# A change to a kernel

A Trainium2 kernel in raw Bass. Each change is traced through the code before it is run; then its result is given, and at the end why.

## The inputs

From the reference program:

~~~python
D_MODEL = 1024
BATCH = 1
SEQ = 256
DEPTH = 1
DEC_BATCH = 8
DEC_SEQ = 1
PAST_LEN = 2048
PAGE_SIZE = 128
D_RNN = D_MODEL
RNN_HEADS = 16
RNN_BLOCK = D_RNN // RNN_HEADS
CONV_W = 4
RG_C = 8.0
SSD_EXPAND = 2
D_INNER = SSD_EXPAND * D_MODEL
SSD_HEAD_DIM = 64
SSD_HEADS = D_INNER // SSD_HEAD_DIM
SSD_GROUPS = 4
HEADS_PER_GROUP = SSD_HEADS // SSD_GROUPS
D_STATE = 128
SSD_CONV_DIM = D_INNER + 2 * SSD_GROUPS * D_STATE
CHUNK = 128
N_EXPERTS = 32
TOP_K = 4
D_EXPERT = D_MODEL
SWIGLU_LIMIT = 7.0
SWIGLU_ALPHA = 1.702
EXPERT_BLOCK = 128
EPS = 1e-6
IN_SPLITS = (D_RNN,
             2 * D_RNN,
             2 * D_RNN + D_INNER,
             2 * D_RNN + D_INNER + SSD_CONV_DIM,
             2 * D_RNN + D_INNER + SSD_CONV_DIM + SSD_HEADS,
             2 * D_RNN + D_INNER + SSD_CONV_DIM + SSD_HEADS + D_MODEL)
N_IN = IN_SPLITS[-1] + D_MODEL
kernel_name = 'hybrid_rglru_ssd_moe_step'
~~~

The reference program's inputs, by name, type and shape:

~~~text
x_prompt: float32 [1, 256, 1024]
x_sample: float32 [8, 1, 1024]
state_lru_conv: float32 [1, 8, 3, 1024]
state_lru_h: float32 [1, 8, 1024]
state_ssd_conv: float32 [1, 8, 3, 3072]
state_ssd: float32 [1, 8, 32, 64, 128]
norm_mix: float32 [1, 1024]
w_in: float32 [1, 1024, 9248]
conv_lru_w: float32 [1, 4, 1024]
conv_lru_b: float32 [1, 1024]
w_rg: float32 [1, 16, 64, 64]
b_rg: float32 [1, 16, 64]
w_ig: float32 [1, 16, 64, 64]
b_ig: float32 [1, 16, 64]
lam: float32 [1, 1024]
w_proj_a: float32 [1, 1024, 1024]
conv_ssd_w: float32 [1, 4, 3072]
conv_ssd_b: float32 [1, 3072]
dt_bias: float32 [1, 32]
a_log: float32 [1, 32]
d_skip: float32 [1, 32]
ssd_norm: float32 [1, 2048]
w_proj_b: float32 [1, 2048, 1024]
w_out: float32 [1, 1024, 1024]
norm_ffn: float32 [1, 1024]
w_router: float32 [1, 1024, 32]
b_router: float32 [1, 32]
w_gate_up: float32 [1, 32, 1024, 2048]
b_gate_up: float32 [1, 32, 2048]
w_down: float32 [1, 32, 1024, 1024]
b_down: float32 [1, 32, 1024]
norm_final: float32 [1024]
~~~

## The kernel

This version passes the check below. Parts that the changes do not touch are left out, as marked.

~~~python
from contextlib import ExitStack
import concourse.bass as bass
from concourse import mybir
from concourse.alu_op_type import AluOpType as ALU
ACT = mybir.ActivationFunctionType
F32 = mybir.dt.float32
U32 = mybir.dt.uint32
I32 = mybir.dt.int32
AXX = mybir.AxisListType.X
P = 128
D = 1024
KT = D // P
TP = 256
TS = 8
# ... lines 15 to 22 left out
E, TOPK, SLOTS = 32, 4, 64
MAXP = -(-NT // SLOTS)
# ... lines 25 to 33 left out
FILLED = sum(map(len, FILL))
SLOT = 2048
NSLOT = 12
BIG = 4 * SLOT
HALF = BIG // 2
PLACES = 5
PAIR = 2 * SLOTS
PAIRS = E // 2
UNITS = 6
SPLIT = range(3, 11)
HALVES = [sum(n % PLACES == q for n in (*SPLIT, 93)) for q in range(PLACES)]
LAPS = [len(range(q, PAIRS * UNITS, PLACES)) for q in range(PLACES)]
WARM = 14
def build(nc, a):
    with ExitStack() as ctx:
        def sb(name, shape, dt=F32):
            return ctx.enter_context(nc.sbuf_tensor(name, shape, dt))
        def sem(name):
            return ctx.enter_context(nc.semaphore(name))
# ... lines 53 to 60 left out
        before = sb("before", [P, P])
# ... lines 62 to 67 left out
        e_no = sb("e_no", [P, E])
# ... lines 69 to 74 left out
        LOW = Z * NT + P
        unit = [ring[:, BIG:2 * BIG], conv_t[:, 0:BIG], ring[:, 2 * BIG:3 * BIG], ring[:, 0:BIG], plain_t[:, LOW:LOW + BIG]]
# ... lines 77 to 143 left out
        xt = plain_t[:, 0:D].rearrange("p (k s) -> p k s", k=KT)
# ... lines 145 to 150 left out
        rows_out = [u_tok[0], u_tok[1], plain_t[:, 0:D]]
# ... lines 152 to 172 left out
        mark, gates_e = scratch(3, E), scratch(3, E)
# ... lines 174 to 176 left out
        ssq, ssq_h = scratch(3), scratch(3, 2)
# ... lines 178 to 181 left out
        n_ffn_x = small[:, 704:712]
# ... lines 183 to 186 left out
        ROWS = (P, P, TS)
# ... lines 188 to 191 left out
        ps = [ctx.enter_context(nc.psum_tensor(f"bank{i}", [P, 512], F32)) for i in range(8)]
# ... lines 193 to 204 left out
        index = {name: n for n, (name, _) in enumerate(uses)}
        assert len(index) == len(uses)
        nth = {name: sum(w == who for _, w in uses[:index[name]]) for name, who in uses}
        def bank(name):
            return ps[2 + index[name] % 6]
# ... lines 210 to 218 left out
        names = """a_ready y_half y_half_copied left_scaled out_left ac_stored acc2_emptied acc_emptied acc_ready bc_stored bias_loaded router_set branch_gated down_bias_loaded cdec_exp
            cdec_ready comb_emptied comb_filled conv_done conv_step da_exp dec_exp dec_in diag_ready
            dskip_loaded dskip_spread dt_exp dt_z ex_set fin_filled final_loaded fs_stored0 fs_stored1
            g1_ready ga_ready gated_ready gates_exp gates_in gates_loaded gates_set gates_zeroed u1_ready h_ready
# ... lines 223 to 229 stand in the diff
        S = {name: sem(name) for name in names}
        st_loaded, st_stored = [sem(f"st_loaded{i}") for i in range(4)], [sem(f"st_stored{i}") for i in range(4)]
        place = [(2, 1), (0, 1), (1, 1), (0, 2), (2, 2), (3, 1), (1, 2), (0, 3)]
        m_spread, c_spread = [sem(f"m_spread{i}") for i in range(2)], [sem(f"c_spread{i}") for i in range(2)]
        x_loaded = [sem(f"x_loaded{t}") for t in range(3)]
        bc_landed = [sem(f"bc_landed{i}") for i in range(2)]
        p_comb = [ps[6], ps[7], ps[4], ps[5]]
# ... lines 237 to 243 stand in the diff
        landed = [sem(f"stream_landed{i}") for i in range(4)]
        unit_landed = [sem(f"unit_landed{i}") for i in range(PLACES)]
        half_landed = [sem(f"half_landed{i}") for i in range(PLACES)]
        columns_landed = [sem(f"columns_landed{i}") for i in range(2)]
# ... lines 248 to 250 left out
            def link(ins):
                count[0] += 1
                ins.then_inc(step, 1)
                eng.wait_ge(step, count[0])
# ... lines 255 to 259 left out
        def _(sp):
            sp.dma_start(x_rows[:, 0, :], a["x_prompt"][0, 0:P, :]).then_inc(x_loaded[0], 16)
            sp.dma_start(x_rows[0:TS, 2, :], a["x_sample"][:, 0, :]).then_inc(x_loaded[2], 16)
            for name, r, n in (("lam", 56, 8), ("ssd_norm", 64, 16)):
                sp.dma_start(rows_b[r:r + n, :], a[name].rearrange("o (t c) -> (o t) c", c=P)).then_inc(S["vec_loaded"], 16)
            for name, r in (("b_rg", 40), ("b_ig", 48)):
                sp.dma_start(rows_b[r:r + 8, :].rearrange("t (h j) -> t h j", h=2),
                              a[name][0].rearrange("(t h) j -> t h j", h=2)).then_inc(S["vec_loaded"], 16)
            sp.dma_start(dsk[0:16, :], a["d_skip"][0].rearrange("(t h) -> t h", h=2)).then_inc(S["dskip_loaded"], 16)
            w_in = a["w_in"][0].rearrange("(k p) c -> p k c", p=P)
            def load_small():
# ... lines 271 to 276 left out
                for w, name in enumerate(("w_rg", "w_ig")):
# ... lines 278 to 283 left out
            for col in W_COL:
                if col == W_COL[1]:
                    load_small()
                for s in range(4):
                    if free_at[s]:
                        sp.wait_ge(S["acc_ready"], free_at[s])
                    sp.dma_start(stream[s].rearrange("p (k c) -> p k c", k=KT),
                                 w_in[:, :, col + 256 * s:col + 256 * s + 256]).then_inc(landed[s], 16)
# ... lines 292 to 294 left out
            def unit_of(j, c):
                if c < 4:
                    return w_gu[2 * j + c // 2, 4 * P * (c % 2):4 * P * (c % 2) + 4 * P, :].rearrange("(p s) n -> p s n", s=4)
                return w_dn[2 * j + c - 4, :, :].rearrange("(p s) n -> p s n", s=8)
            def load_unit(j, c, n):
                sp.dma_start(unit[n], unit_of(j, c).rearrange("p s n -> p (s n)")).then_inc(unit_landed[n], 16)
            def load_half(j, c, n, h, landed):
# ... lines 302 to 307 stand in the diff
            for w, k in ((a["w_proj_a"], KT), (a["w_proj_b"], 2 * KT), (a["w_out"], KT)):
                width = SLOT // k
                wv = w[0].rearrange("(k p) c -> p k c", p=P)
                for c in range(D // width):
                    s = c % 4
                    sp.wait_ge(S["acc_ready"], free_at[s])
                    sp.dma_start(stream[s].rearrange("p (k c) -> p k c", k=k),
                                 wv[:, :, c * width:(c + 1) * width]).then_inc(landed[s], 16)
# ... lines 316 to 326 left out
            load_half(0, 4, 4, 0, unit_landed[4])
# ... lines 328 to 330 left out
            load_half(0, 3, 3, 0, unit_landed[3])
            sp.wait_ge(S["acc_ready"], 96)
            load_half(0, 3, 3, 1, half_landed[3])
            load_half(0, 4, 4, 1, half_landed[4])
            def load_pair(p, m, q, first=0, split=(), final=False):
                j = PLACES * m + q
                for c in range(first, UNITS):
                    n = (q + c) % PLACES
                    used = 2 * UNITS * PAIRS * p + 2 * UNITS * j + 2 * (c - PLACES)
                    if c in split or final and c == 3:
                        for h in range(2):
                            sp.wait_ge(S["w_used"], used + 1 + h)
                            second = half_landed[n]
                            load_half(j, c, n, h, second if h else unit_landed[n])
                        continue
                    sp.wait_ge(S["w_used"], used + 2)
                    if final and c >= 4:
                        load_half(j, c, n, 0, unit_landed[n])
                    else:
                        load_unit(j, c, n)
                if final:
                    for h in range(2):
# ... lines 353 to 359 stand in the diff
                with sp.Fori(1, PAIRS // PLACES) as m:
                    for q in range(PLACES):
                        load_pair(p, m, q)
                load_pair(p, PAIRS // PLACES, 0, final=True)
            load_pairs(0)
            sp.wait_ge(S["passes_ready"], 1)
            n_passes = sp.value_load(passes[TS - 1:TS, 0:1], min_val=1, max_val=MAXP)
            with sp.If(n_passes > 1):
                with sp.Fori(1, n_passes) as p:
                    sp.wait_ge(S["w_used"], 2 * UNITS * PAIRS * p)
                    for c in range(3):
                        load_unit(0, c, c)
                    load_half(0, 3, 3, 0, unit_landed[3])
                    load_half(0, 3, 3, 1, half_landed[3])
# ... lines 374 to 384 stand in the diff
        @block.gpsimd
        def _(pool):
            link = linker(pool, pool_step)
# ... lines 388 to 400 left out
            nc.gpsimd.iota(e_no[:, :], pattern=[[1, E]], base=0, channel_multiplier=0,
# ... lines 402 to 408 left out
            def store_state(i):
                pool.wait_ge(S["st_done"], i + 1)
# ... lines 411 to 422 left out
            def spread(dst, c, g, landed):
                nc.gpsimd.dma_start(dst, ac_dram[HPG * g:HPG * g + HPG, CHUNK * c:CHUNK * c + CHUNK].unsqueeze(0)
                                    .to_broadcast([P, HPG, CHUNK])).then_inc(landed, 16)
            def load_bc(half):
                for g in range(GROUPS):
                    src = bc_dram[4 * half:4 * half + 4, :].rearrange("b (w g n) -> g b w n", w=2, g=GROUPS)[g]
                    nc.gpsimd.dma_start(bc[half][32 * g:32 * g + 32], src.unsqueeze(0).to_broadcast([32, 4, 2, NS])).then_inc(bc_landed[half], 16)
# ... lines 430 to 476 left out
                    wait_stored(i - 1)
                    load_state(i + 3)
            pool.wait_ge(S["ys_out"], 16)
# ... lines 480 to 489 stand in the diff
            rows = [("conv_ssd_w", 0, 96, "o j (t c) -> (o j t) c"), ("conv_ssd_b", 96, 24, "o (t c) -> (o t) c")]
            for name, r, n, pat in rows:
                act.dma_start(rows_a[r:r + n, :], a[name].rearrange(pat, c=P)).then_inc(S["vec_loaded"], 16)
            rows = [("conv_lru_w", 0, 32, "o j (t c) -> (o j t) c"), ("conv_lru_b", 32, 8, "o (t c) -> (o t) c"),
                    ("norm_ffn", 80, 8, "o (t c) -> (o t) c"), ("norm_mix", 88, 8, "o (t c) -> (o t) c")]
            for name, r, n, pat in rows:
                act.dma_start(rows_b[r:r + n, :], a[name].rearrange(pat, c=P)).then_inc(S["vec_loaded"], 16)
# ... lines 497 to 499 left out
            act.wait_ge(S["ssq0_set"], 1)
            nc.scalar.activation(x_sq[1], x_rows[:, 1, :], ACT.Square, accum_out=ssq0[:, 1:2]).then_inc(S["sq0_ready"], 1)
# ... lines 502 to 509 left out
            def take_tiles(first, end):
                for t in range(first, end):
                    act.wait_ge(S["acc_ready"], t + 1)
                    if t < NCONV:
                        nc.scalar.copy(cin[:, t, HIST:HIST + TP], ps[t % 2][:, 0:TP])
                        nc.scalar.copy(cin[:, t, S_IN + HIST * TS:CIN], ps[t % 2][:, TP:NT]).then_inc(S["acc_emptied"], 1)
                    elif t < NCONV + NPLAIN:
                        to = t - NCONV if t < 56 else (t - 56 + GB if t < 64 else t - 64 + GA)
                        nc.scalar.copy(plain[:, to, :], ps[t % 2][:, 0:NT]).then_inc(S["acc_emptied"], 1)
                    else:
                        nc.scalar.copy(xnT[:, t - NCONV - NPLAIN, :], ps[t % 2][:, 0:NT]).then_inc(S["acc_emptied"], 1)
            take_tiles(0, 4)
            act.wait_ge(S["lam_abs"], 1)
            nc.scalar.activation(lt[1], lt[1], ACT.Exp, scale=-1.0).then_inc(S["lam_exp"], 1)
# ... lines 524 to 527 left out
            nc.scalar.activation(dtw[1], dtw[1], ACT.Exp, scale=-1.0).then_inc(S["dt_exp"], 1)
# ... lines 529 to 533 left out
            act.wait_ge(S["wdec_in"], 1)
            nc.scalar.activation(wdec, wdec, ACT.Exp).then_inc(S["wdec_exp"], 1)
# ... lines 536 to 575 left out
            ins.then_inc(S["u_ready"], 1)
            act.wait_ge(S["u_ready"], 1)
# ... lines 578 to 633 left out
            first = 48 + FILLED
# ... lines 635 to 659 left out
            nc.scalar.activation(y_rms, b[0:GROUPS, 0:NT], ACT.Sqrt, bias=eps_col[0:GROUPS, :], scale=4.0 / 2048).then_inc(emptied["s"], 1)
# ... lines 661 to 664 left out
            act.dma_start(b_router, a["b_router"].to_broadcast([P, E])).then_inc(S["router_loaded"], 16)
            for n in range(4):
                act.dma_start(bias_rows[E * n:E * n + E, :], a["b_gate_up"][0][:, D * (n % 2):D * (n % 2) + D]).then_inc(S["bias_loaded"], 16)
            act.dma_start(n_ffn_x.rearrange("p (u s) -> p u s", u=2),
# ... lines 669 to 672 left out
            act.dma_start(y_out[0:E, :], a["b_down"][0]).then_inc(S["down_bias_loaded"], 16)
            def square_u(t, h):
                act.wait_ge(S["u_filled"], 3 * h + t + 1)
                nc.scalar.activation(u_junk[t][h][0:ROWS[t], :], p_u[t][h][0:ROWS[t], :], ACT.Square,
                                     accum_out=ssq_h[0:ROWS[t], t, h:h + 1]).then_inc(S["usq_ready"], 1)
            def root_u(t):
                act.wait_ge(S["part_ready"], t + 1)
                act.wait_ge(S["usq_ready"], 4 + t)
                nc.scalar.activation(ssq[0:ROWS[t], t:t + 1], ssq_h[0:ROWS[t], t, 1:2], ACT.Sqrt, bias=ssq_p[0:ROWS[t], t:t + 1],
                                     scale=1.0 / D).then_inc(S["urms_ready"], 1)
# ... lines 683 to 687 left out
            for h in range(2):
                for t, n in enumerate(ROWS):
                    act.wait_ge(S["rstd_ready"], t + 1)
                    scaled = u_tok[t][0:n, 512 * h:512 * h + 512] if t < 2 else us[32 * h:32 * h + n, :]
                    nc.scalar.activation(scaled.rearrange("n (s p) -> n s p", s=4),
                                         p_u[t][h][0:n, :].rearrange("n (p s) -> n s p", s=4), ACT.Copy,
                                         scale=rstd_u[0:n, t:t + 1]).then_inc(S["u_taken"], 1)
            def take_right(i, bank):
                act.wait_ge(S["xt_filled"], 2 * i + 2)
# ... lines 697 to 702 stand in the diff
            def take_hidden(m, to, bank=p_ht):
# ... lines 704 to 714 stand in the diff
            act.wait_ge(S["passes_ready"], 1)
# ... lines 716 to 726 stand in the diff
                squash(2 * i + 1, g_last if final else p_gu[1][0][:, :])
                if final:
                    take_hidden(2 * i + 1, ht_last, p_ht_last)
                    nc.scalar.activation(rstd_u[:, 0:1], ones[:, 0:1], ACT.Sqrt)
# ... lines 731 to 733 left out
                def take_y(x):
                    act.wait_ge(S["w_used"], 2 * UNITS * i + 10 + 2 * x)
                    for h in range(2):
                        ins = nc.scalar.copy(y_out[SLOTS * x:SLOTS * x + SLOTS, 512 * h:512 * h + 512], p_y[x][SLOTS * h:SLOTS * h + SLOTS, :])
                    return ins
                act.wait_ge(S["w_used"], 2 * UNITS * i + 10)
                take_hidden(2 * i + 1, ht)
                take_y(0)
                take_right(i + 1, p_xt[1])
# ... lines 743 to 749 stand in the diff
                with act.Fori(0, (PAIRS - 4) // 4) as q:
                    for n in range(4):
                        take_pair(p, 4 * q + 3 + n)
                take_pair(p, PAIRS - 1, final=True)
            def square_rows(t, h):
                n = ROWS[t]
                act.wait_ge(S["fin_filled"], 6 * n_passes + (3 * h + t))
                nc.scalar.activation(squares[0:n, t, 512 * h:512 * h + 512], p_rows[t][h][0:n, :],
                                     ACT.Square, accum_out=ssq_h[0:n, t, h:h + 1]).then_inc(S["usq_ready"], 1)
            def root_rows(t):
                n = ROWS[t]
                act.wait_ge(S["part_ready"], 4 + t)
                act.wait_ge(S["usq_ready"], 10 + t)
                nc.scalar.activation(ssq[0:n, t:t + 1], ssq_h[0:n, t, 1:2], ACT.Sqrt, bias=ssq_p[0:n, t:t + 1],
                                     scale=1.0 / D).then_inc(S["urms_ready"], 1)
# ... lines 765 to 769 left out
            act.wait_ge(S["rstd_ready"], 6)
            act.wait_ge(S["left_scaled"], 3)
            nc.scalar.activation(rows_out[2][0:TS, 0:512], rows_out[2][0:TS, 0:512], ACT.Copy,
                                 scale=ssq[0:TS, 2:3]).then_inc(S["last_left"], 1)
        @block.tensor
        def _(pe):
            pe.wait_ge(S["ident_set"], 1)
            def turn(out, src, k):
                return nc.tensor.transpose(out, src, ident[0:k, 0:k])
# ... lines 779 to 791 left out
            pe.wait_ge(S["vec_loaded"], 160)
            b = open_bank("vec")
            turn(b[:, 0:120], rows_a[0:120, :], 120)
            turn(b[:, 128:224], rows_b[0:96, :], 96).then_inc(filled, 1)
# ... lines 796 to 803 left out
            def in_tile(g, t):
                slot, m = t // 2, t % 2
                if m == 0:
                    pe.wait_ge(landed[slot], 16 * g + 16)
                first = isinstance(g, int) and g == t == 0
# ... lines 809 to 836 left out
            turn(b[:, 64:80], rows_c[0:16, :], 16).then_inc(filled, 1)
# ... lines 838 to 927 left out
            def project(g0, k_tiles, x_of, tiles0, first=0, end=8, ready=None):
                per = 16 // k_tiles
                for t in range(first, end):
                    c, m = t // per, t % per
                    s, n = c % 4, tiles0 + t
                    if m == 0:
                        pe.wait_ge(landed[s], 16 * (g0 + c // 4) + 16)
# ... lines 935 to 965 left out
            def turn_u(t, h, js):
# ... lines 967 to 969 left out
                if js[-1] == 3:
                    ins.then_inc(S["u_filled"], 1)
# ... lines 972 to 974 left out
            pe.wait_ge(emptied["s"], sum(w == "s" for _, w in uses))
            pe.wait_ge(emptied["v"], sum(w == "v" for _, w in uses))
# ... lines 977 to 994 left out
            ins.then_inc(S["logits_filled"], 1)
# ... lines 996 to 998 left out
            mm(p_rank0[:, 0:E], before[:, :], mark[:, 0, :], True, True).then_inc(S["rank0_filled"], 1)
            pe.wait_ge(S["u_taken"], 2)
            keep_busy(p_first[0], 2)
            pe.wait_ge(S["mark_ready"], 2)
            mm(p_rank12[:, 0:E], ones[:, :], mark[:, 0, :], True, False).then_inc(S["fin_filled"], 5)
# ... lines 1004 to 1006 left out
            mm(p_rank12[0:TS, E:2 * E], before[0:TS, 0:TS], mark[0:TS, 2, :], False, True).then_inc(S["rank12_filled"], 1)
            def gather(bank, ks, ts=range(3), ends=None):
                ends = ks[-1] if ends is None else ends
                for t in ts:
                    for k in ks:
                        out = bank[:, P * (k % 4):P * (k % 4) + P]
                        if t < 2:
                            ins = mm(out, u_tok[t][:, P * k:P * k + P], pick[:, t].rearrange("p w s -> p (w s)"), t == 0 and k == ks[0], False)
                        else:
                            rows = slice(32 * (k // 4), 32 * (k // 4) + TS)
                            ins = mm(out, us[rows, P * (k % 4):P * (k % 4) + P], pick[rows, t].rearrange("p w s -> p (w s)"), False, k == ends)
                return ins
            def gather_samples(banks):
                for s in range(4):
                    for h in range(2):
                        ins = gather(banks[h], [4 * h + s], [2], 4 * h + 3)
                        if s == 3:
                            ins.then_inc(S["xt_filled"], 1)
            def gather_second():
                gather(p_first[0], range(2, 4)).then_inc(S["xt_filled"], 1)
            LEFT, RIGHT = range(4), range(4, KT)
            pe.wait_ge(S["u_taken"], 3)
# ... lines 1029 to 1031 left out
            ins.then_inc(S["early_filled"], 1)
            gather_second()
            pe.wait_ge(S["passes_ready"], 1)
            n_passes = pe.value_load(passes[TS - 1:TS, 0:1], min_val=1, max_val=MAXP)
            pe.wait_ge(S["bias_loaded"], 80)
            pe.wait_ge(S["u_taken"], 6)
            def turn_hidden(m, bank=p_ht):
                pe.wait_ge(S["ha_ready"], m + 1)
                cols = h_act.rearrange("p (q t) -> p t q", t=4)
                for c in range(4):
                    ins = turn(bank[:, P * c:P * c + P], cols[:, c, :], P)
# ... lines 1043 to 1047 left out
            def turn_rest(t, h):
                n = ROWS[t]
                for c in range(4):
                    mm(p_rows[t][h][0:n, P * c:P * c + P], xT[:, 4 * h + c, P * t:P * t + n], ident[:, :], c == 0, False)
            def add_last(t, h):
                n = ROWS[t]
                mm(p_rows[t][h][0:n, :], pgt[:, P * t:P * t + n], y_out[:, 512 * h:512 * h + 512], False, True).then_inc(S["fin_filled"], 1)
            def pair(p, m, q, final=False, first=False):
                i = PAIRS * p + PLACES * m + q
                def arrived(c):
                    n = (q + c) % PLACES
                    pe.wait_ge(unit_landed[n], 16 * (LAPS[n] * p + UNITS * m + q + (q + c) // PLACES + 1))
                    return unit[n]
                def half_arrived(slot, nth):
                    pe.wait_ge(half_landed[slot], 16 * (HALVES[slot] * p + nth))
                def second_half(c):
                    n = UNITS * q + c
                    if isinstance(m, int) and m == 0 and n in SPLIT:
                        half_arrived(n % PLACES, 1 + sum(o % PLACES == n % PLACES for o in SPLIT if o < n))
                    if final and c == 3:
                        half_arrived(3, HALVES[3])
                def bias(x):
                    for n in range(4):
                        ins = mm(p_gu[x][n % 2][SLOTS * (n // 2):SLOTS * (n // 2) + SLOTS, :],
                           pick_e[E * n:E * n + E, x, :], e_bias[E * n:E * n + E, :], not (first and x == 0), False)
                    return ins
                def gate_up(x, k):
                    c, row = 2 * x + k // 4, k % 4
                    w = arrived(c)
                    if row == 2:
                        second_half(c)
                    cols = w[:, 2 * D * row:2 * D * row + 2 * D].rearrange("p (b q g t) -> p b g q t", b=2, g=2, t=4)
# ... lines 1080 to 1085 stand in the diff
                    return (ht_last if final and x else ht)[:, s % 4, SLOTS * (s // 4):SLOTS * (s // 4) + SLOTS]
# ... lines 1087 to 1092 stand in the diff
                            ins = mm(p_y[x][SLOTS * half:SLOTS * half + SLOTS, :], hidden(x, s),
                                     w[:, D * s + 512 * half:D * s + 512 * half + 512], s == 0, s == KT - 1)
                        if s % 4 == 3:
                            ins.then_inc(S["w_used"], 1)
                def down_both(rows, halves, landed_of):
                    w = [landed_of(x) for x in range(2)]
                    for half in halves:
                        for s in rows:
                            for x in range(2):
                                ins = mm(p_y_last[half][SLOTS * x:SLOTS * x + SLOTS, :], hidden(x, s),
                                         w[x][:, D * s + 512 * half:D * s + 512 * half + 512], s == 0, s == KT - 1)
# ... lines 1104 to 1110 stand in the diff
                    pe.wait_ge(S["y_copied"], i + 1)
                    pe.wait_ge(S["pgt_ready"], i + 1)
                    for c in range(KT):
# ... lines 1114 to 1120 stand in the diff
                    bias(0)
                for k in range(KT):
                    if first and k == 2:
# ... lines 1124 to 1139 stand in the diff
                    pe.wait_ge(S["comb_emptied"], KT * i + KT + 2)
                    for half in range(2):
# ... lines 1142 to 1150 stand in the diff
                        pe.wait_ge(S["comb_emptied"], KT * i + KT + 2)
                        turn_hidden(2 * i)
                        pe.wait_ge(S["pg_ready"], i + 1)
                        for t, n in enumerate(ROWS):
                            ins = turn(p_pg[:, P * t:P * t + n], pg[0:n, t].rearrange("p w s -> p (w s)"), n)
                        ins.then_inc(S["pg_filled"], 1)
                pe.wait_ge(S["ht_ready"], 2 * i + 1)
                if not final:
                    if first:
# ... lines 1160 to 1163 left out
                        gather(p_xt[0], LEFT, range(2))
                    else:
                        pe.wait_ge(S["pick_ready"], i + 1)
                        gather(p_xt[0], LEFT, range(2))
                        down(0, range(KT))
                        turn_hidden(2 * i + 1)
                    gather(p_xt[1], RIGHT, range(2))
                    gather_samples(p_xt)
# ... lines 1172 to 1185 left out
                down_both(range(4, KT), [1], columns_of(1)).then_inc(S["w_used"], 4)
# ... lines 1187 to 1192 left out
            with pe.Fori(0, n_passes) as p:
                with pe.If(p > 0):
                    pe.wait_ge(S["pick_ready"], PAIRS * p)
                    pe.wait_ge(S["y_copied"], PAIRS * p + 1)
                    gather(p_early, range(2)).then_inc(S["early_filled"], 1)
# ... lines 1198 to 1206 left out
        def _(dve):
            link = linker(dve, dve_step)
            V = nc.vector
            def done(name, ins):
                ins.then_inc(S[name], 1)
# ... lines 1212 to 1216 left out
            dve.wait_ge(S["ssq0_set"], 1)
# ... lines 1218 to 1222 left out
            dve.wait_ge(S["sq0_ready"], 1)
# ... lines 1224 to 1229 left out
            done("vec_set", V.tensor_copy(vec[:, 0:56], b[:, 168:224]))
            V.tensor_copy(cvec[:, :, 0:24], b[:, 0:120].rearrange("p (j t) -> p j t", j=5))
            V.tensor_copy(cvec[:, :, 24:32], b[:, 128:168].rearrange("p (j t) -> p j t", j=5)).then_inc(emptied["v"], 1)
            dve.wait_ge(S["vec_set"], 1)
# ... lines 1234 to 1320 left out
            done("wdec_in", V.tensor_tensor(wdec[:, 1, :], wdec[:, 0, :], last[:, 1, :], ALU.add))
# ... lines 1322 to 1338 left out
            def step_state(i):
# ... lines 1340 to 1344 left out
                done("st_done", V.scalar_tensor_tensor(out=s_i, in0=s_i, scalar=da_s[:, i:i + 1], in1=o_i, op0=ALU.mult, op1=ALU.add))
                dve.wait_ge(S["st_done"], i + 1)
# ... lines 1347 to 1352 left out
            dve.wait_ge(S["u_ready"], 1)
# ... lines 1354 to 1367 left out
            dve.wait_ge(S["wdec_exp"], 1)
# ... lines 1369 to 1449 left out
            for t in range(KT):
                dve.wait_ge(S["acc_ready"], 80 + t + 1)
                V.tensor_tensor(plain[:, GB + t, :], plain[:, GB + t, :], ps[t % 2][:, 0:NT], ALU.mult).then_inc(S["acc2_emptied"], 1)
# ... lines 1453 to 1457 left out
                done("pick_ready", ins)
            def take_left(i, bank):
                dve.wait_ge(S["xt_filled"], 2 * i + 1)
# ... lines 1461 to 1467 stand in the diff
                dve.wait_ge(S["xt_filled"], 2 * i + 1)
                done("xt_left", V.tensor_tensor(xt[:, 2:4, :], p_first[0][:, PAIR * 2:PAIR * 4].rearrange("p (k s) -> p k s", k=2),
                                                n_ffn_x[:, 2:4].unsqueeze(2).to_broadcast([P, 2, PAIR]), ALU.mult))
# ... lines 1471 to 1481 left out
            done("router_set", V.tensor_tensor(w_router, w_router, n_ffn.unsqueeze(2).to_broadcast([P, KT, E]), ALU.mult))
            V.memset(slot_of, 0.0)
            V.memset(logits_left, LOWEST)
            V.memset(gates_e, 0.0)
            V.tensor_tensor(one_of[:, 0:E], ident[:, 0:E], ident[:, E:2 * E], ALU.add)
            V.tensor_tensor(tmp_e, ident[:, 2 * E:3 * E], ident[:, 3 * E:4 * E], ALU.add)
            link(V.memset(one_of[:, E:E + 2], 0.0))
            link(V.tensor_tensor(one_of[:, 0:E], one_of[:, 0:E], tmp_e, ALU.add))
            pick_experts(0)
            for t in range(KT):
                dve.wait_ge(S["acc_ready"], 88 + t + 1)
                V.tensor_tensor(xT[:, t, :], xT[:, t, :], ps[t % 2][:, 0:NT], ALU.add).then_inc(S["acc2_emptied"], 1)
                if t == KT - 2:
                    for w, n in enumerate(ROWS):
                        dve.wait_ge(S["usq_ready"], w + 1)
                        done("part_ready", V.tensor_scalar(ssq_p[0:n, w:w + 1], ssq_h[0:n, w, 0:1], 1.0 / D, EPS, ALU.mult, ALU.add))
            def token_logits(t):
                n = ROWS[t]
                dve.wait_ge(S["urms_ready"], t + 1)
                done("rstd_ready", V.reciprocal(rstd_u[0:n, t:t + 1], ssq[0:n, t:t + 1]))
                dve.wait_ge(S["rstd_ready"], t + 1)
                link(V.scalar_tensor_tensor(out=logits[0:n, t, 0:E], in0=p_logits[0:n, E * t:E * t + E], scalar=rstd_u[0:n, t:t + 1],
                                            in1=b_router[0:n, :], op0=ALU.mult, op1=ALU.add))
                link(V.max(top[0:n, t, :], logits[0:n, t, 0:E]))
                link(V.memset(top[0:n, t, TOPK:8], LOWEST))
                return V.match_replace(left[0:n, t, :], top[0:n, t, :], logits[0:n, t, :], LOWEST)
            def mark_tokens(t0, n):
                w = slice(t0, t0 + n)
                done("mark_ready", V.tensor_tensor(mark[:, w, :], left[:, w, 0:E], logits[:, w, 0:E], ALU.not_equal))
            def place_tokens(t, rank, at=0):
                n = ROWS[t]
                return V.scalar_tensor_tensor(out=slot_of[at:at + n, t, 0:E], in0=rank, scalar=1.0, in1=mark[0:n, t, :], op0=ALU.add, op1=ALU.mult)
            def pick_first(t):
                done("pick0_ready", V.tensor_tensor(pick[:, t], slot_no[:, 0:SLOTS].unsqueeze(1).to_broadcast([P, 2, SLOTS]),
                                                    slot_of[:, t, 0:2].unsqueeze(2).to_broadcast([P, 2, SLOTS]), ALU.is_equal))
            dve.wait_ge(S["parts_filled"], 1)
            done("parts_taken", V.tensor_copy(parts, p_parts[:, 0:NT]))
            dve.wait_ge(S["logits_filled"], 1)
# ... lines 1520 to 1523 left out
            mark_tokens(1, 2)
            dve.wait_ge(S["mark_ready"], 2)
            dve.wait_ge(S["rank0_filled"], 1)
# ... lines 1527 to 1536 stand in the diff
            link(V.tensor_scalar(steps_f[0:TS], slot_no[0:TS, 0:MAXP * SLOTS:SLOTS], most[0:TS], None, ALU.is_le))
            link(V.tensor_reduce(passes_f[0:TS], steps_f[0:TS], AXX, ALU.add))
            done("passes_ready", V.tensor_copy(passes[0:TS], passes_f[0:TS]))
            take_early(0)
            take_second(0)
            V.memset(y_out[E:2 * E, :], 0.0)
            done("comb_emptied", V.memset(y_out[SLOTS:P, :], 0.0))
            done("comb_emptied", V.memset(pgt, 0.0))
            for t, n in enumerate(ROWS):
                done("gates_in", V.tensor_scalar(gates[0:n, t, :], logits[0:n, t, 0:E], top[0:n, t, 0:1], None, ALU.subtract))
            dve.wait_ge(S["gates_exp"], 1)
            for t, n in enumerate(ROWS):
                ins = V.tensor_tensor_reduce(tmp_g[0:n, t, :], gates[0:n, t, :], mark[0:n, t, :], 1.0, 0.0, ALU.mult, ALU.add, gate_sum[0:n, t:t + 1])
            link(ins)
            for t, n in enumerate(ROWS):
                ins = V.reciprocal(gate_sum[0:n, t:t + 1], gate_sum[0:n, t:t + 1])
            link(ins)
            for t, n in enumerate(ROWS):
                done("gates_set", V.tensor_scalar(gates_e[0:n, t, :], tmp_g[0:n, t, :], gate_sum[0:n, t:t + 1], None, ALU.mult))
# ... lines 1556 to 1558 left out
            def swiglu(i, x, last=False):
                m = 2 * i + x
                dve.wait_ge(S["w_used"], 2 * UNITS * i + 4 * (x + 1))
                gate, up = p_gu[x][0][:, :], p_gu[x][1][:, :]
                V.tensor_scalar(g_last if last else gate, gate, 7.0, None, ALU.min).then_inc(S["g1_ready"], 1)
                V.tensor_scalar(u_last if last else up, up, 7.0, -7.0, ALU.min, ALU.max).then_inc(S["u1_ready"], 1)
                dve.wait_ge(S["g1_ready"], m + 1)
                dve.wait_ge(S["u1_ready"], m + 1)
                if last:
                    V.scalar_tensor_tensor(out=u_last, in0=u_last, scalar=1.0, in1=g_last, op0=ALU.add, op1=ALU.mult).then_inc(S["ug_ready"], 1)
                    dve.wait_ge(S["ug_ready"], m + 1)
                    dve.wait_ge(S["sg_ready"], m + 1)
                    V.tensor_tensor(h_act, u_last, h_act, ALU.mult).then_inc(S["ha_ready"], 1)
                    return
                dve.wait_ge(S["sg_ready"], m + 1)
                V.tensor_tensor(h_act, gate, h_act, ALU.mult).then_inc(S["ug_ready"], 1)
                dve.wait_ge(S["ug_ready"], m + 1)
                V.scalar_tensor_tensor(out=h_act, in0=up, scalar=1.0, in1=h_act, op0=ALU.add, op1=ALU.mult).then_inc(S["ha_ready"], 1)
            n_passes = dve.value_load(passes[TS - 1:TS, 0:1], min_val=1, max_val=MAXP)
# ... lines 1578 to 1590 stand in the diff
                        swiglu(i, 0)
                    swiglu(i, 1, final)
                    pick_experts(0 if final else j + 1)
                    if final:
                        dve.wait_ge(S["w_used"], 2 * UNITS * i + 2 * UNITS)
                        done("y_copied", V.tensor_copy(y_out[:, 512:D], p_y_last[1][:, :]))
                        return
                    take_left(i + 1, p_xt[0])
                with dve.If(p > 0):
                    take_early(p)
                    take_second(PAIRS * p)
                work(0, first=True)
                for j in range(1, 3):
                    work(j)
                with dve.Fori(0, (PAIRS - 4) // 4) as q:
                    for n in range(4):
                        work(4 * q + 3 + n)
                work(PAIRS - 1, True)
            def scale_rows(n_done, t):
                n = ROWS[t]
                dve.wait_ge(S["urms_ready"], 4 + n_done)
                done("rstd_ready", V.reciprocal(ssq[0:n, t:t + 1], ssq[0:n, t:t + 1]))
                dve.wait_ge(S["rstd_ready"], 4 + n_done)
                done("out_ready", V.scalar_tensor_tensor(out=rows_out[t][0:n, 512:D], in0=p_rows[t][1][0:n, :], scalar=ssq[0:n, t:t + 1],
                                                         in1=n_final[0:n, 512:D], op0=ALU.mult, op1=ALU.mult))
            dve.wait_ge(S["final_loaded"], 16)
            for t, n in enumerate(ROWS):
                dve.wait_ge(S["usq_ready"], 7 + t)
                done("part_ready", V.tensor_scalar(ssq_p[0:n, t:t + 1], ssq_h[0:n, t, 0:1], 1.0 / D, EPS, ALU.mult, ALU.add))
# ... lines 1620 to 1625 stand in the diff
        'w_gate_up', 'b_gate_up', 'w_down', 'b_down', 'norm_final']
_CONV = 3072
_OUTS = [(1, TP, D), (TS, 1, D), (1, 1, HIST, D), (1, 1, D), (1, 1, HIST, _CONV), (1, 1, HEADS, HD, NS),
         (1, TS, HIST, D), (1, TS, D), (1, TS, HIST, _CONV), (1, TS, HEADS, HD, NS)]
def kernel(**inputs):
# ... lines 1631 to 1640 left out
    for i, shape in enumerate(_OUTS):
# ... lines 1642 to 1645 left out
~~~

## The check

Each version is built for the chip and then run in the instruction-level simulator with its race detector on. The run must end, and the outputs must be finite and agree with the reference within bounds. A version can fail by a data race, a semaphore race, a deadlock, NaN or inf, wrong values, a read of memory that it has not written, or a refusal by the build. The simulator fills memory that was never written with NaN and refuses most reads of bytes that still belong to an earlier tile. The race detector takes semaphore waits and drains, with what follows from them, as order. Queue order serves between TensorE's matmuls and transposes, except in the row-tile case below; on another engine it does not order a compute instruction's write after an earlier compute instruction's read, whatever the distance. It also counts as data races, when nothing orders them, two engines on one PSUM bank and 32-partition quadrant, reads included; two matmuls from different row tiles of one tiling mode into one bank and quadrant; and two Pool instructions in which different Q7 cores both read or both write the same 16 partitions, the cores being counted from each operand's start partition. A wait on an engine's compute instruction covers its earlier compute instructions. Most reads of SBUF or PSUM bytes last written under another tensor's name are refused, padding included.

## Change 1, to the kernel above

~~~diff
--- before.py
+++ after.py
@@ -223,7 +223,7 @@
             ha_ready heads_loaded hist_loaded hist_stored hl_stored ht_filled ht_ready ident_set lam_abs lam_exp
             m_ready mark_ready merged_ready out_ready outer_ready passes_ready pg_filled pg_ready pgt_ready
             pick_e_ready pick_ready rms_ready router_loaded sg_ready silu_done smp_ready sqrt_done
-            sq0_ready ssq0_set st_done u_ready u_filled u_taken usq_ready part_ready urms_ready rstd_ready second_used ug_ready vec_loaded vec_set w_used wdec_exp wdec_in logits_filled rank0_filled rank12_filled early_filled early_taken
+            sq0_ready ssq0_set st_done u_ready u_filled u_taken usq_ready part_ready urms_ready rstd_ready half_used ug_ready vec_loaded vec_set w_used wdec_exp wdec_in logits_filled rank0_filled rank12_filled early_filled early_taken
             pick0_ready last_left parts_filled parts_taken
             x_var x_diag xs_back xs_out xn_ready xt_filled xt_left xt_right xw_ready y_copied y_final y_step y_stored ys_back ys_out
             ysq_ready ysum_ready ypair_ready masks_set yr_ready yz_ready z_silu""".split()
@@ -237,7 +237,7 @@
         p_u = [[ps[2], ps[6]], [ps[3], ps[7]], [ps[4], ps[5]]]
         u_junk = [[v[:, 512 * h:512 * h + 512] for h in range(2)] for v in rows_out]
         p_parts, p_logits, p_rank0, p_rank12, p_early = ps[5], ps[0], ps[1], ps[2], ps[0]
-        p_first, p_xt, p_y, p_ht, p_pg = ps[3:5], ps[0:2], ps[4:6], ps[6], ps[7]
+        p_first, p_xt, p_y, p_ht, p_pg = ps[3:6], ps[0:2], ps[4:6], ps[6], ps[7]
         p_rows = [ps[4:6], [ps[7], ps[2]], [ps[3], ps[6]]]
         p_y_last, p_ht_last = ps[0:2], ps[1]
         p_gu = [ps[0:2], ps[2:4]]
@@ -302,6 +302,8 @@
                 rows = 2 if c < 4 else 4
                 sp.dma_start(unit[n][:, HALF * h:HALF * h + HALF],
                              unit_of(j, c)[:, rows * h:rows * h + rows, :].rearrange("p s n -> p (s n)")).then_inc(landed, 16)
+            def load_rows(j, c, n, r0, r1, landed):
+                sp.dma_start(unit[n][:, D * r0:D * r1], unit_of(j, c)[:, r0:r1, :].rearrange("p s n -> p (s n)")).then_inc(landed, 16)
             def load_columns(j, c, n, h, landed):
                 dst = unit[n][:, HALF:BIG].rearrange("p (s n) -> p s n", s=4)
                 sp.dma_start(dst[:, :, 512 * h:512 * h + 512], unit_of(j, c)[:, 4:8, 512 * h:512 * h + 512]).then_inc(landed, 16)
@@ -353,7 +355,12 @@
                         for c in (4, 5):
                             load_columns(j, c, (q + c) % PLACES, h, columns_landed[h])
             def load_pairs(p):
-                load_pair(p, 0, 0, first=5, split=(5,))
+                sp.wait_ge(S["half_used"], 2 * p + 1)
+                load_rows(0, 5, 0, 0, 2, unit_landed[0])
+                sp.wait_ge(S["w_used"], 2 * UNITS * PAIRS * p + 1)
+                load_rows(0, 5, 0, 2, 4, columns_landed[0])
+                sp.wait_ge(S["w_used"], 2 * UNITS * PAIRS * p + 2)
+                load_rows(0, 5, 0, 4, 8, half_landed[0])
                 load_pair(p, 0, 1, split=range(5))
                 for q in range(2, PLACES):
                     load_pair(p, 0, q)
@@ -374,11 +381,12 @@
                     for h in range(2):
                         load_half(0, 4, 4, h, half_landed[4] if h else unit_landed[4])
                     load_pairs(p)
-            sp.wait_ge(S["second_used"], n_passes)
+            sp.wait_ge(S["half_used"], 2 * n_passes)
             sp.dma_start(n_final, a["norm_final"].rearrange("(o d) -> o d", o=1).to_broadcast([P, D])).then_inc(S["final_loaded"], 16)
             for t in range(3):
-                sp.wait_ge(S["out_ready"], t + 1)
-                sp.wait_ge(*((S["out_left"], t + 1) if t < 2 else (S["last_left"], 1)))
+                sp.wait_ge(S["out_ready"], (1, 3, 4)[t])
+                if t != 1:
+                    sp.wait_ge(S["last_left" if t else "out_left"], 1)
                 dst = a["out_1"][:, 0, :] if t == 2 else a["out_0"][0, P * t:P * t + P, :]
                 sp.dma_start(dst, rows_out[t][0:ROWS[t], :]).then_inc(S["y_stored"], 16)
             sp.wait_ge(S["y_stored"], 48)
@@ -480,10 +488,9 @@
             nc.gpsimd.dma_start(ys, y_dram.rearrange("(t q) b -> q t b", q=P)).then_inc(S["ys_back"], 16)
             for n in range(4):
                 pool.wait_ge(st_stored[n], (48, 32, 32, 16)[n])
-            for t in range(2):
-                pool.wait_ge(S["left_scaled"], t + 1)
-                pool.wait_ge(S["rstd_ready"], 4 + t)
-                nc.gpsimd.tensor_scalar(rows_out[t][:, 0:512], rows_out[t][:, 0:512], ssq[:, t:t + 1], None, ALU.mult).then_inc(S["out_left"], 1)
+            pool.wait_ge(S["left_scaled"], 1)
+            pool.wait_ge(S["rstd_ready"], 4)
+            nc.gpsimd.tensor_scalar(rows_out[0][:, 0:512], rows_out[0][:, 0:512], ssq[:, 0:1], None, ALU.mult).then_inc(S["out_left"], 1)
         @block.scalar
         def _(act):
             act.dma_start(x_rows[:, 1, :], a["x_prompt"][0, P:2 * P, :]).then_inc(x_loaded[1], 16)
@@ -697,6 +704,16 @@
                 for k in range(4, KT):
                     ins = nc.scalar.activation(xt[:, k, :], bank[:, P * (k - 4):P * (k - 4) + P], ACT.Copy, scale=n_ffn_x[:, k:k + 1])
                 ins.then_inc(S["xt_right"], 1)
+            def first_right(p):
+                act.wait_ge(S["early_filled"], 2 * p + 2)
+                for k in range(4, 6):
+                    ins = nc.scalar.activation(xt[:, k, :], p_first[1][:, P * (k - 4):P * (k - 4) + P], ACT.Copy, scale=n_ffn_x[:, k:k + 1])
+                ins.then_inc(S["early_taken"], 1)
+            def last_right(p):
+                act.wait_ge(S["xt_filled"], 2 * PAIRS * p + 2)
+                for k in range(6, KT):
+                    ins = nc.scalar.activation(xt[:, k, :], p_first[2][:, P * (k - 4):P * (k - 4) + P], ACT.Copy, scale=n_ffn_x[:, k:k + 1])
+                ins.then_inc(S["xt_right"], 1)
             def squash(m, gate):
                 act.wait_ge(S["g1_ready"], m + 1)
                 nc.scalar.activation(h_act, gate, ACT.Sigmoid, scale=1.702).then_inc(S["sg_ready"], 1)
@@ -704,11 +721,12 @@
                 act.wait_ge(S["ht_filled"], m + 1)
                 nc.scalar.copy(to.rearrange("p c s -> p (c s)"), bank[:, :]).then_inc(S["ht_ready"], 1)
             act.wait_ge(S["bias_loaded"], 80)
-            take_right(0, p_first[1])
+            first_right(0)
             act.wait_ge(S["gates_in"], 3)
             for t, n in enumerate(ROWS):
                 ins = nc.scalar.activation(gates[0:n, t, :], gates[0:n, t, :], ACT.Exp)
             ins.then_inc(S["gates_exp"], 1)
+            last_right(0)
             act.wait_ge(S["comb_emptied"], 2)
             act.wait_ge(S["down_bias_loaded"], 16)
             nc.scalar.copy(y_out[:, 0:1], y_out[:, 0:1]).then_inc(S["y_copied"], 1)
@@ -716,11 +734,11 @@
             n_passes = act.value_load(passes[TS - 1:TS, 0:1], min_val=1, max_val=MAXP)
             def take_pair(p, j, final=False, first=False):
                 i = PAIRS * p + j
+                squash(2 * i, p_gu[0][0][:, :])
                 if first:
                     with act.If(p < 1):
                         act.wait_ge(S["pg_filled"], 1)
                         nc.scalar.copy(pgt[0:E, :], p_pg[0:E, 0:NT]).then_inc(S["pgt_ready"], 1)
-                squash(2 * i, p_gu[0][0][:, :])
                 take_hidden(2 * i, ht)
                 act.wait_ge(S["pg_filled"], i + 2)
                 nc.scalar.copy(pgt, p_pg[:, 0:NT]).then_inc(S["pgt_ready"], 1)
@@ -743,7 +761,8 @@
                 take_y(1).then_inc(S["y_copied"], 1)
             with act.Fori(0, n_passes) as p:
                 with act.If(p > 0):
-                    take_right(PAIRS * p, p_first[1])
+                    first_right(p)
+                    last_right(p)
                 take_pair(p, 0, first=True)
                 for j in range(1, 3):
                     take_pair(p, j)
@@ -1080,6 +1099,8 @@
                     for n in range(4):
                         ins = mm(p_gu[x][n // 2][SLOTS * (n % 2):SLOTS * (n % 2) + SLOTS, :].rearrange("s (q t) -> s q t", t=4),
                                  xt[:, k, SLOTS * x:SLOTS * x + SLOTS], cols[:, n // 2, n % 2], first and x == k == 0, k == KT - 1)
+                    if first and x == k == 0:
+                        ins.then_inc(S["half_used"], 1)
                     if k % 2:
                         ins.then_inc(S["w_used"], 1)
                 def hidden(x, s):
@@ -1087,6 +1108,8 @@
                 def down(x, rows):
                     w = arrived(4 + x)
                     for s in rows:
+                        if first and x and s == 2:
+                            pe.wait_ge(columns_landed[0], 48 * p + 16)
                         if s == 4:
                             second_half(4 + x)
                         for half in range(2):
@@ -1104,7 +1127,7 @@
                     return ins
                 def columns_of(half):
                     def landed_of(x):
-                        pe.wait_ge(columns_landed[half], 32 * p + 32)
+                        pe.wait_ge(columns_landed[half], (48 - 16 * half) * (p + 1))
                         return unit[(q + 4 + x) % PLACES]
                     return landed_of
                 def combine_all():
@@ -1114,7 +1137,7 @@
                         combine(i, c)
                 pe.wait_ge(S["pick_e_ready"], i + 1)
                 if first:
-                    pe.wait_ge(S["early_taken"], p + 1)
+                    pe.wait_ge(S["early_taken"], 2 * p + 1)
                 else:
                     pe.wait_ge(S["xt_left"], i + 1)
                     pe.wait_ge(S["xt_right"], i + 1)
@@ -1124,16 +1147,14 @@
                         pe.wait_ge(S["xt_left"], i + 1)
                     if first and k == 4:
                         bias(0)
+                        pe.wait_ge(S["early_taken"], 2 * p + 2)
+                    if first and k == 6:
                         pe.wait_ge(S["xt_right"], i + 1)
                     gate_up(0, k)
                     if first and k == 1:
-                        gather(p_first[1], RIGHT).then_inc(S["xt_filled"], 1)
+                        gather(p_first[1], range(4, 6)).then_inc(S["early_filled"], 1)
                     if first and k == 3:
-                        with pe.If(p < 1):
-                            pe.wait_ge(S["gates_set"], 3)
-                            for t, n in enumerate(ROWS):
-                                ins = turn(p_pg[0:E, P * t:P * t + n], gates_e[0:n, t, :], n)
-                            ins.then_inc(S["pg_filled"], 1)
+                        gather(p_first[2], range(6, KT)).then_inc(S["xt_filled"], 1)
                     if k == 3 and not first:
                         combine_all()
                 if final:
@@ -1142,9 +1163,15 @@
                         turn_rest(0, half)
                 ins = bias(1)
                 if final:
-                    ins.then_inc(S["second_used"], 1)
+                    ins.then_inc(S["half_used"], 1)
                 for k in range(KT):
                     gate_up(1, k)
+                    if first and k == 1:
+                        with pe.If(p < 1):
+                            pe.wait_ge(S["gates_set"], 3)
+                            for t, n in enumerate(ROWS):
+                                ins = turn(p_pg[0:E, P * t:P * t + n], gates_e[0:n, t, :], n)
+                            ins.then_inc(S["pg_filled"], 1)
                     if first and k == 3:
                         combine_all()
                     if k == (4 if first else 3):
@@ -1461,7 +1488,7 @@
                 done("xt_left", V.tensor_tensor(xt[:, 0:4, :], bank[:, :].rearrange("p (k s) -> p k s", k=4),
                                                 n_ffn_x[:, 0:4].unsqueeze(2).to_broadcast([P, 4, PAIR]), ALU.mult))
             def take_early(p):
-                dve.wait_ge(S["early_filled"], p + 1)
+                dve.wait_ge(S["early_filled"], 2 * p + 1)
                 done("early_taken", V.tensor_tensor(xt[:, 0:2, :], p_early[:, 0:PAIR * 2].rearrange("p (k s) -> p k s", k=2),
                                                     n_ffn_x[:, 0:2].unsqueeze(2).to_broadcast([P, 2, PAIR]), ALU.mult))
             def take_second(i):
@@ -1527,10 +1554,10 @@
             link(place_tokens(0, p_rank0[:, 0:E]))
             pick_first(0)
             dve.wait_ge(S["rank12_filled"], 1)
-            place_tokens(1, p_rank12[:, 0:E])
+            link(place_tokens(1, p_rank12[:, 0:E]))
+            pick_first(1)
             place_tokens(2, p_rank12[0:TS, E:2 * E])
             link(place_tokens(2, p_rank12[0:TS, E:2 * E], 32))
-            pick_first(1)
             pick_first(2)
             link(V.tensor_tensor(tmp_e[0:TS, :], mark[0:TS, 2, :], p_rank12[0:TS, E:2 * E], ALU.add))
             link(V.tensor_reduce(most[0:TS], tmp_e[0:TS, :], AXX, ALU.max))
@@ -1578,13 +1605,13 @@
             with dve.Fori(0, n_passes) as p:
                 def work(j, final=False, first=False):
                     i = PAIRS * p + j
+                    if first:
+                        swiglu(i, 0)
                     dve.wait_ge(S["pg_filled"], i + 1)
                     done("pg_ready", V.tensor_tensor(pg, pick, gates_e[:, :, bass.ds(2 * j, 2)].unsqueeze(3).to_broadcast([P, 3, 2, SLOTS]), ALU.mult))
                     dve.wait_ge(S["xt_filled"], 2 * i + 2)
                     dve.wait_ge(S["pg_ready"], i + 1)
                     pick_tokens(p + 1 if final else p, 0 if final else j + 1)
-                    if first:
-                        swiglu(i, 0)
                     for c in range(KT):
                         accumulate(i, c)
                     if not first:
@@ -1620,6 +1647,8 @@
                 done("left_scaled", V.tensor_tensor(rows_out[t][0:n, 0:512], p_rows[t][0][0:n, :], n_final[0:n, 0:512], ALU.mult))
             for t in range(3):
                 scale_rows(t, t)
+                if t == 1:
+                    done("out_ready", V.tensor_scalar(rows_out[1][:, 0:512], rows_out[1][:, 0:512], ssq[:, 1:2], None, ALU.mult))
 _INS = ['x_prompt', 'x_sample', 'state_lru_conv', 'state_lru_h', 'state_ssd_conv', 'state_ssd', 'norm_mix', 'w_in',
         'conv_lru_w', 'conv_lru_b', 'w_rg', 'b_rg', 'w_ig', 'b_ig', 'lam', 'w_proj_a', 'conv_ssd_w', 'conv_ssd_b',
         'dt_bias', 'a_log', 'd_skip', 'ssd_norm', 'w_proj_b', 'w_out', 'norm_ffn', 'w_router', 'b_router',
~~~

### Trace

1. Hunks, in order.
- Names: `second_used` becomes `half_used`.
- `p_first` grows to `ps[3:6]`, so `p_first[2]` is `ps[5]`.
- `load_rows` added; it writes `unit[n][:, D*r0:D*r1]`.
- `load_pairs`: unit 5 arrives in three pieces on `unit_landed[0]`, `columns_landed[0]`, `half_landed[0]`.
- SP tail: waits on `half_used` and `out_ready` (1, 3, 4); no `out_left` wait for t = 1.
- Pool: scales only `rows_out[0]`.
- ACT: `first_right` (ps[4], xt 4..5) and `last_right` (ps[5], xt 6..7); `squash(2*i)` moves ahead of the first `pgt` copy.
- PE: `half_used` increment, a wait in `down`, new `columns_landed` totals, `early_taken` counts of 2 per pass, RIGHT gather split, gate transposes moved to x = 1, k = 1.
- DVE: `take_early` count, order of `place_tokens`/`pick_first`, `swiglu(i, 0)` before `pg`, a left-half scaling of `rows_out[1]`.

2. Does each `load_rows` overwrite only consumed weights? Slot 0 first holds gate/up unit 0: row r occupies columns 2D·r to 2D·r+2D.
- `half_used` rises on the last matmul of `gate_up(0, 0)`, which reads row 0, columns 0..2047. Rows 0..2 of the down unit take D·0..D·2 = 0..2047.
- `w_used` +1 follows k = 1 (columns 2048..4095); rows 2..4 take exactly these.
- `w_used` +2 follows k = 3; rows 4..8 take 4096..8191, the remaining half.

PE's own earlier wait on `unit_landed[0]` orders the old load before these writes. Pieces and consumption match.

3. Is `half_used` counted right? There is one increment in the first pair and one on `bias(1)` in the final pair, so 2 per pass, both from PE. Pass 0 waits for 1, pass 1 for 3, and SP's end for 2·n_passes, the same point at which `second_used` rose. No printed line still uses the old name.

4. Do the reads wait for all three pieces? In the first pair `down(1, ...)` calls `arrived(5)`: n = 0, threshold 16·(0 + 0 + 0 + 1 + 1) = 32. Unit 0 gives 16, rows 0..2 give 32. At s = 2 it waits for `columns_landed[0]` ≥ 48p+16. At s = 4, `second_half(5)` asks `half_landed[0]` for nth 1, i.e. 16, which rows 4..8 give. Unit 10 (pair 1, c = 4, slot 0) then supplies the second, and HALVES[0] stays 2 (n = 5, 10).

The exact row ranges given to `down(1, ...)` in the first pair are in left-out lines; the last two of the three waits hang on s itself.

5. `columns_landed[0]` now carries 16 + 16 + 16 per pass, `columns_landed[1]` 32. `(48 - 16 * half) * (p + 1)` gives 48(p+1) and 32(p+1). Can different increments meet the wait of 48p+16? The column loads belong to the final pair, whose slots PE frees long after `down(1)` of pair 0, and PE waits for 48(p+1) before the next pass's piece is issued, since that piece needs `half_used` 2p+3. The DMA page warns about sharing a semaphore between DMAs in flight; the two column loads share one, but the wait is for their full total.

6. `early_taken` now has two writers, DVE and ACT. Can PE's wait for 2p+1 be met by ACT? ACT's `first_right(p)` waits `early_filled` ≥ 2p+2. That increment sits on `gather(p_first[1], range(4, 6))`, which PE issues after its own 2p+1 wait and `gate_up(0, 1)`. Only DVE can supply 2p+1, so the meaning is unique. At 2p+2 both have landed, which is waited before k = 4 reads xt[:, 4]. DVE waits `early_filled` 2p+1, the first gather of that pass.

7. `xt_filled`: `gather_second` gives 2i+1, the new k = 3 gather gives 2i+2. `last_right` waits 2·PAIRS·p+2, and `xt_right` reaches i+1 before k = 6. Columns: k = 4, 5 go to 0 and 128, k = 6, 7 to 256 and 384; the readers use P·(k−4), the same places. Each gather starts its bank with start true at t = 0, k = ks[0]; per the Trainium skill's PSUM page that clears the bits over the whole bank, so the second k overwrites and then accumulates.

8. Bank ps[5] is newly used here. Who touched it before?
- Pass 0: `p_parts`, read by DVE before `rstd_ready`, and `p_u[2][1]`, read by ACT; PE waited `u_taken` 6, which follows `rstd_ready`.
- Later passes: `p_comb[3]`, whose DVE reads PE waited out through `comb_emptied` in the final pair, then `p_rows[0]`, read only after the loop.
- Afterwards: `combine_all` in x = 1 writes ps[4] and ps[5], after PE's `early_taken` 2p+2 and `xt_right` waits cover both ACT reads.

Within a gather the t = 2 matmuls for k of 4 and up all use rows 32..39, so no second 32-row tile enters that bank.

9. Deadlock in pass 0? PE through k = 1 needs DVE's `take_early`. ACT `first_right` follows. DVE proceeds through `take_second` (PE's earlier gather), the memsets and `gates_in`; ACT exponentiates; DVE sets `gates_set`; ACT runs `last_right` after PE's k = 3 gather; PE passes k = 6. DVE `swiglu(0, 0)` needs `w_used` 4 and `sg_ready` 1. ACT now squashes before waiting for `pg_filled` 1, and this reordering is needed since DVE may sit in swiglu. PE's x = 1, k = 1 waits `gates_set` 3, already reached. Then ACT copies `pgt`, PE combines, and DVE, past `pg_filled` 1 and `pg_ready`, accumulates. PE's `turn_hidden` finds `ha_ready` 1 and `comb_emptied`. No cycle.

10. ps[7] holds the gate transposes, then `combine_all` writes ps[7] too. It waits `pgt_ready` i+1, i.e. ACT's copy. Before the transposes, ps[7] was `p_u[1][1]`, covered by `u_taken` 6. For p > 0 the `pg_filled` i+1 wait is met by the previous pair. DVE's `pick_tokens` still follows `xt_filled` 2i+2, so all gathers have finished reading `pick`.

Could the earlier squash write `h_act` over bytes still wanted? The allocation of `h_act` is left out; nothing printed shows an alias.

11. `place_tokens(1)` is now linked before `pick_first(1)` reads slot_of[:, 1]. The linked second placement of t = 2 covers the unlinked first one before `pick_first(2)`. Increment order of `pick0_ready` stays 0, 1, 2.

12. Tail: `out_ready` is 1 after row set 0, 2 after set 1's right half, 3 after set 1's new left scaling, 4 after set 2. SP's (1, 3, 4) match, with `out_left` for 0 and `last_left` for 2. The new DVE op reads what DVE wrote under `left_scaled`; the vector page says same-engine read-after-write needs a semaphore. `scale_rows(1, 1)` waits `rstd_ready` ≥ 5, on DVE's reciprocal issued after the left products, which covers those writes and ssq[:, 1]. Pool's scaling and DVE's `out_ready` ops write different row sets or columns.

13. Weighing: no fault was found. The riskiest access is the refill of slot 0 under `gate_up(0, ...)`, closed by `ins.then_inc(S["half_used"], 1)` against columns 0..2047 only, with `columns_landed[0]` guarding rows 2 and 3. Remaining doubt lies in left-out aliases such as `h_act`. The forecast is a pass.

Verdict before the run: it passes the check (chance of passing: 87 in 100).

### Result

The version passed the check. It also gave the right result on a Trainium2 chip.

## Why change 1 passed

A near version failed with a semaphore race:

~~~text
SemaphoreRace: PE (I-3927) waits for semaphore $247 half_landed0 >= 16, which can be met by SP (I-190) (incremented it to 16) and also by SP (I-192) (incremented it to 32): on hardware the wait may pass after either.
~~~

From that version to this one:

~~~diff
--- before.py
+++ after.py
@@ -42,5 +42,5 @@
 UNITS = 6
 SPLIT = range(3, 11)
-HALVES = [sum(n % PLACES == q for n in (PLACES, *SPLIT, 93)) for q in range(PLACES)]
+HALVES = [sum(n % PLACES == q for n in (*SPLIT, 93)) for q in range(PLACES)]
 LAPS = [len(range(q, PAIRS * UNITS, PLACES)) for q in range(PLACES)]
 WARM = 14
@@ -359,5 +359,5 @@
                 load_rows(0, 5, 0, 0, 2, unit_landed[0])
                 sp.wait_ge(S["w_used"], 2 * UNITS * PAIRS * p + 1)
-                load_rows(0, 5, 0, 2, 4, half_landed[0])
+                load_rows(0, 5, 0, 2, 4, columns_landed[0])
                 sp.wait_ge(S["w_used"], 2 * UNITS * PAIRS * p + 2)
                 load_rows(0, 5, 0, 4, 8, half_landed[0])
@@ -1083,5 +1083,5 @@
                     n = UNITS * q + c
                     if isinstance(m, int) and m == 0 and n in SPLIT:
-                        half_arrived(n % PLACES, 1 + sum(o % PLACES == n % PLACES for o in (PLACES, *SPLIT) if o < n or o == n == PLACES))
+                        half_arrived(n % PLACES, 1 + sum(o % PLACES == n % PLACES for o in SPLIT if o < n))
                     if final and c == 3:
                         half_arrived(3, HALVES[3])
@@ -1110,5 +1110,5 @@
                     for s in rows:
                         if first and x and s == 2:
-                            half_arrived(0, 1)
+                            pe.wait_ge(columns_landed[0], 48 * p + 16)
                         if s == 4:
                             second_half(4 + x)
@@ -1128,5 +1128,5 @@
                 def columns_of(half):
                     def landed_of(x):
-                        pe.wait_ge(columns_landed[half], 32 * p + 32)
+                        pe.wait_ge(columns_landed[half], (48 - 16 * half) * (p + 1))
                         return unit[(q + 4 + x) % PLACES]
                     return landed_of
~~~

The easiest place to break was the split refill of slot 0. Its last two pieces are both in flight, because SP issues rows 4..8 after waiting only for `w_used`, never for rows 2..4 to land.

The near version put both pieces on `half_landed[0]`. PE's `half_arrived(0, 1)` at `s == 2` asked for 16, which either DMA can supply. The message names `half_landed0 >= 16` and SP's I-190 and I-192, likely those two loads. The rule is in the message, and the DMA page warns of it: two in-flight DMAs sharing a semaphore can fill each other's count.

Here rows 2..4 use `columns_landed[0]`, and PE waits `48 * p + 16`. Other increments there are the final pair's two column loads. Those are issued after PE passed this wait, and PE waits for 48(p+1) before its next `half_used` increment lets SP issue the next pass's piece.

`half_landed[0]` then gets 16 from rows 4..8 and 32 from unit 10's second half, issued after `w_used` 12, past PE's wait at `s == 4`. `HALVES[0]` is 2 (n = 5, 10), and the column totals are 48 and 32 per pass.

The trace in hindsight. Steps 4 and 5 decided it: they recount each landing semaphore and ask who can meet 48p+16.

Step 9 is false in "this reordering is needed since DVE may sit in swiglu". PE's transposes wait only for `gates_set` 3, which DVE raises before swiglu, so `pg_filled` would come and ACT could copy first. Its "already reached" is also unproven: `last_right` follows the exponentials on ACT, and no wait puts `gates_set` before it. PE would simply wait there.

Step 8 omits `p_y[1]` as a user of `ps[5]`; `y_copied` in `combine_all` covers it. The row ranges in step 4 and the placement of `h_act` in step 10 rest on left-out lines; the run shows no fault from either.

To carry over. When one DMA load is split into pieces that can be in flight together, give each separately awaited piece its own semaphore, or one on which every increment that its wait does not count is ordered after that wait or after the increments that it counts, and recount every total on the borrowed semaphore.
